# A change to a kernel

A Trainium2 kernel in Tile. Each change is traced through the code before it is run; then its result is given, and at the end why.

## The inputs

From the reference program:

~~~python
D_MODEL = 1024
BATCH = 1
SEQ = 256
DEPTH = 1
GRID_W = 64
CTX_LEN = 256
N_MIXERS = 3
MIX_SHORTCONV = 0
MIX_HYENA = 1
MIX_ATTN = 2
CONV_W = 3
EPS = 1e-6
HY_ORDER = 2
HY_EMB = 33
HY_BANDS = (HY_EMB - 1) // 2
HY_FILTER_HIDDEN = 64
HY_FAST_DECAY = 0.3
HY_SLOW_DECAY = 1.5
HY_TARGET = 1e-2
HEAD_DIM = 128
N_Q_HEADS = D_MODEL // HEAD_DIM
N_KV_HEADS = 2
Q_PER_KV = N_Q_HEADS // N_KV_HEADS
AXIS_DIM = HEAD_DIM // 2
ROPE_THETA = 10000.0
Q_BLOCK = 128
N_EXPERTS = 16
EC_CAPACITY_FACTOR = 2
D_EXPERT = D_MODEL
POOL_WIDTH = D_MODEL // 2
POOL_WINDOWS = (2, 4, 8, 16)
POOL_GROUPS = len(POOL_WINDOWS)
POOL_GROUP_DIM = POOL_WIDTH // POOL_GROUPS
HEAD_DIM_2 = 64
ATTN_WIDTH = D_MODEL - POOL_WIDTH
ATTN_HEADS = ATTN_WIDTH // HEAD_DIM_2
MIX_WIDTH = POOL_WIDTH + ATTN_WIDTH
MOBA_BLOCK = 256
MOBA_TOPK = 3
Q_CHUNK = 128
MEM_LEN = 256
XATTN_HEADS = 4
XATTN_HEAD_DIM = D_MODEL // XATTN_HEADS
D_FF = 2816
CONV_WIDTH = 3
_drawn_inputs = setup_inputs
def setup_inputs(seed=0):
    out = dict(first_inputs(seed))
    for name, value in second_inputs(seed + 1).items():
        if name != "x":
            out[name + "_2"] = value
    return out
def setup_inputs(seed=0):
    import zlib
    import numpy as np
    out = dict(_drawn_inputs(seed))
    spreads = {}
    factors = {'ada_b': 3.322,
     'norm_g': 3.599,
     'q_norm_g_2': 5.714,
     'k_norm_g_2': 5.043,
     'norm_xattn_g_2': 5.977,
     'norm_mem_g_2': 4.188,
     'xq_norm_g_2': 5.873,
     'xk_norm_g_2': 6.696,
     'conv_b_2': 64.0,
     'pool_scale_2': 8.0,
     'norm_ffn_g_2': 8.0}
    for name, (base, spread) in spreads.items():
        noise = np.random.default_rng([zlib.crc32(name.encode()), seed]).standard_normal(out[name].shape)
        drawn = base * np.exp(spread * noise) if base else spread * noise
        out[name] = jnp.asarray(drawn.astype(out[name].dtype))
    for name, factor in factors.items():
        out[name] = (out[name] * factor).astype(out[name].dtype)
    return out
~~~

## The kernel

This version passes the check below. Parts that the changes do not touch are left out, as marked.

~~~python
from contextlib import ExitStack
import concourse.bass as bass
import concourse.tile as tile
from concourse import mybir
from concourse._compat import with_exitstack
from concourse.bass import ds, ts
F32 = mybir.dt.float32
F32R = mybir.dt.float32r
BF16 = mybir.dt.bfloat16
AF = mybir.ActivationFunctionType
ALU = mybir.AluOpType
AX = mybir.AxisListType
PSUM = bass.MemoryType.PSUM
P = 128
S = 256
D = 1024
KT = D // P
NE = 16
CAP = 32
DFF = 2816
NF = DFF // P
EPS = 1e-6
POOL_WINDOWS = (2, 4, 8, 16)
VECS = [
# ... lines 25 to 38 left out
VOFF = {}
# ... lines 40 to 43 left out
NVEC = _n
COFF = {"ident": 0, "iota": 128, "cos": 160, "sin": 288, "inv": 416, "mask": 480}
NCONST = 608
class Pipe:
    def __init__(self, lag):
        self.lag = lag
        self.q = []
        self.due = []
    def add(self, prep, pe, post=None):
        got = prep() if prep else None
        self.q.append([pe, post, got])
        if len(self.q) > 1:
            self._ready(self.q[-2])
        while len(self.q) > self.lag:
            self._pop()
    def _ready(self, e):
        if e[2] is not None and e[2][-1] is not None:
            e[2][-1]()
            e[2] = (*e[2][:-1], None)
    def job(self, fn, *a):
        self.add(None, lambda: fn(*a))
    def later(self, n, fn, *a):
        self.due.append([n, fn, a])
    def _pop(self):
        self._ready(self.q[0])
        pe, post, got = self.q.pop(0)
        if got is None:
            pe()
        else:
            pe(*got[:-1])
        due, self.due = self.due, []
        for d in due:
            d[0] -= 1
        self.due = [d for d in due if d[0] > 0]
        if post:
            post()
        for d in due:
            if d[0] <= 0:
                d[1](*d[2])
    def flush(self):
        while self.q:
            self._pop()
        while self.due:
            due, self.due = self.due, []
            for d in due:
                d[1](*d[2])
@with_exitstack
def dit_blocks_kernel(
# ... lines 92 to 113 left out
    outT: bass.AP,
    dbg=None,
):
    nc = tc.nc
    mm = nc.tensor.matmul
    ctx.enter_context(tc.manual_schedule())
    cp = ctx.enter_context(tc.tile_pool(name="cp", bufs=1))
    wr = ctx.enter_context(tc.tile_pool(name="wr", bufs=5))
    sp = ctx.enter_context(tc.tile_pool(name="sp", bufs=3))
    pacc = ctx.enter_context(tc.tile_pool(name="pacc", bufs=4, space=PSUM))
    pb = ctx.enter_context(tc.tile_pool(name="pb", bufs=4, space=PSUM))
    sm = ctx.enter_context(tc.tile_pool(name="sm", bufs=2))
    pipe = Pipe(3)
    vec = cp.tile([P, NVEC], F32, name="vec")
    nc.scalar.dma_start(vec, vecs)
    resid = cp.tile([P, KT, S], F32, name="resid")
    nc.sync.dma_start(resid, xT)
    con = cp.tile([P, 480], F32, name="con")
    nc.scalar.dma_start(con, consts[:, 0:480])
    poolw = cp.tile([P, 4, P], F32, name="poolw")
    qkg = cp.tile([P, 4, 64], F32, name="qkg")
    def V(name, i=0, n=1):
        o = VOFF[name] + i
        return vec[:, o : o + n]
    def C(name, n, i=0):
        o = COFF[name] + i
        return con[:, o : o + n]
    gg = cp.tile([P, 2], F32, name="gg")
    nc.gpsimd.tensor_mul(gg, V("xq_norm_g_2", 0, 2), V("xk_norm_g_2", 0, 2))
    ident = C("ident", P)
    ones = cp.tile([P, 1], F32, name="ones")
    nc.gpsimd.memset(ones, 1.0)
    half = cp.tile([P, 16], F32, name="half")
    nc.gpsimd.memset(half, -0.5)
    identb = cp.tile([P, P], BF16, name="identb")
    nc.gpsimd.tensor_copy(identb, ident)
    maskb = cp.tile([P, P], BF16, name="maskb")
    def actA(n):
        return cp.tile([P, 2, KT, S], F32R, tag="actA", name=n)
    def actB(n):
        return cp.tile([P, 2, KT, S], F32R, tag="actB", name=n)
    def f(ap):
        return ap.bitcast(F32)
    uid = [0]
    def nm(s):
        uid[0] += 1
        return f"{s}_{uid[0]}"
    extra = []
    nload = [0]
    def load(src, pieces=1, cols=False):
        nload[0] += 1
        pool = extra[0] if extra and nload[0] % 6 == 0 else wr
        t = pool.tile([P, 4096], F32, tag=f"w_{pool.name}", name=nm("w"))
        t = t.rearrange("p (a b) -> p a b", b=src.shape[2])[:, 0 : src.shape[1]]
        n = src.shape[2 if cols else 1] // pieces
        for i in range(pieces):
            sl = (slice(None), slice(None), ts(i, n)) if cols else (slice(None), ts(i, n))
            nc.sync.dma_start(t[sl], src[sl])
        return t
    def load_cols(w, c0, pieces=1, cols=False):
        return load(w[:, c0 : c0 + 512].rearrange("(k p) n -> p k n", p=P), pieces, cols)
    def load_rows(w, r0, n=512, pieces=1):
        return load(w[r0 : r0 + n, :].rearrange("(k p) n -> p k n", p=P), pieces)
    def split_w(wap):
        a, b = wap.shape[1], wap.shape[2]
        hi = sp.tile([P, a, b], F32R, tag="whi", name=nm("whi"), bufs=4)
        lo = sp.tile([P, a, b], F32R, tag="wlo", name=nm("wlo"))
        nc.scalar.copy(hi, wap)
        return hi, lo, lambda: nc.vector.tensor_sub(lo, wap, f(hi))
    def bank(pool, n="b"):
        return pool.tile([P, 512], F32, tag=pool.name, name=nm(n))
    def products(ps, hi, lo, act, ks, k0, first, last, **kw):
        for part in (ks[:-1], ks[-1:]):
            for k in part:
                mm(ps, hi[:, k], act[:, 0, k0 + k], start=(first and k == ks[0]), stop=False, **kw)
                mm(ps, hi[:, k], act[:, 1, k0 + k], start=False, stop=False, **kw)
            for k in part:
                mm(ps, lo[:, k], act[:, 0, k0 + k], start=False, stop=(last and k == ks[-1]), **kw)
    def proj_chan(w, act, post, pool=None):
        pool = pool or pb
        box = []
        def pe(hi, lo):
            box.append(bank(pool)[:, 0:S])
            products(box[0], hi, lo, act, range(KT), 0, True, True)
        pipe.add(lambda: split_w(w), pe, lambda: post(box[0]))
    def proj_part(w, act, banks, ms, k0, post=None):
        n = w.shape[1]
        out = lambda m: banks[m % 4][:, ts(m // 4, S)]
        def pe(hi, lo):
            for i, m in enumerate(ms):
                products(
                    out(m), hi[:, :, ts(i, P)], lo[:, :, ts(i, P)], act, range(n), k0, k0 == 0 and m < 4, k0 + n == KT, skip_group_check=True
                )
        def fin():
            for m in ms:
                post(m, out(m))
        pipe.add(lambda: split_w(w), pe, fin if post else None)
    def proj_tok(w, act, post, pool=None):
        pool = pool or pb
        pss = []
        def piece(k2):
            def pe(hi, lo):
                if k2 == 0:
                    pss.extend(bank(pool) for _ in range(2))
                for i in range(2):
                    k = 2 * k2 + i
                    for t in range(2):
                        mm(pss[t], act[:, 0, k, ts(t, P)], hi[:, i], start=(k == 0), stop=False)
                        mm(pss[t], act[:, 1, k, ts(t, P)], hi[:, i], start=False, stop=False)
                for i in range(2):
                    k = 2 * k2 + i
                    for t in range(2):
                        mm(pss[t], act[:, 0, k, ts(t, P)], lo[:, i], start=False, stop=(k == KT - 1))
            def fin():
                if k2 == KT // 2 - 1:
                    for t in range(2):
                        post(t, pss[t])
            pipe.add(lambda: split_w(w[:, 2 * k2 : 2 * k2 + 2]), pe, fin)
        return [lambda k2=k2: piece(k2) for k2 in range(KT // 2)]
    def square(src):
        sq = sm.tile([P, S], F32, tag="sq", name=nm("sq"))
        nc.scalar.activation(sq, src, AF.Square)
        return sq
    def add_square(total, src, first):
        if first:
            nc.scalar.activation(total, src, AF.Square)
        else:
            nc.gpsimd.tensor_add(total, total, square(src))
    def sum_sq(ssp, sq, first=True, last=True):
        for t in range(2):
            mm(ssp[:, t : t + 1], sq[:, ts(t, P)], ones, start=(first and t == 0), stop=last, skip_group_check=True)
    def rstd_of(ss, scale, n):
        a = sm.tile([P, n], F32, tag=f"rs_a{n}", name=nm("rsa"))
        nc.vector.tensor_scalar(a, ss, scale, EPS, ALU.mult, ALU.add)
        r = sm.tile([P, n], F32, tag=f"rs_r{n}", name=nm("rsr"))
        nc.gpsimd.tensor_tensor(r, a, half[:, 0:n], ALU.pow)
        return r
    def bcast_cols(ps, r):
        for t in range(2):
            mm(ps[:, ts(t, P)], r[:, t : t + 1].to_broadcast([P, P]), ident, start=True, stop=True)
    def rstd_bcast(r):
        ps = bank(pb)
        bcast_cols(ps[:, 0:S], r)
        rb = sm.tile([P, S], F32, tag="rb", name=nm("rb"), bufs=1)
        nc.vector.tensor_copy(rb, ps[:, 0:S])
        return rb
    def split_act(act, k, src):
        nc.scalar.copy(act[:, 0, k], src)
        nc.vector.tensor_sub(act[:, 1, k], src, f(act[:, 0, k]))
    def split_scaled(act, k, src, col):
        nc.scalar.activation(act[:, 0, k], src, AF.Copy, scale=col)
        def low():
            nc.vector.scalar_tensor_tensor(act[:, 1, k], src, col, f(act[:, 0, k]), ALU.mult, ALU.subtract)
        return low
    mcol = cp.tile([P, 48], F32, name="mcol")
    siluc = cp.tile([P, 8], F32, name="siluc")
# ... lines 270 to 272 left out
    mo = moe.enter_context(tc.tile_pool(name="mo", bufs=1))
    with (
        tc.tile_pool(name="pa", bufs=1) as pa,
        tc.tile_pool(name="pa2", bufs=2) as pa2,
        tc.tile_pool(name="wx", bufs=1) as wx,
    ):
        extra.append(wx)
        def ada_load(g, q, pieces=1):
            return load(ada_w[256 * q : 256 * q + 256, 2048 * g : 2048 * g + 2048].rearrange("(k p) n -> p k n", p=P), pieces)
        ada_ps = {}
        rows = {}
        def ada_piece(g, q, w):
# ... lines 285 to 296 left out
            if q == 3:
                rows[g] = pa2.tile([P, 512], F32, tag="rows", name=nm("rows"), bufs=1)
                nc.vector.tensor_copy(rows[g], ada_ps[g])
        def ada_turn(g):
            tp = bank(pacc, "adat")
            for b in range(4):
                nc.tensor.transpose(tp[:, ts(b, P)], rows[g][:, ts(b, P)], ident)
            nc.vector.tensor_add(
                mcol[:, 16 * g : 16 * g + 16].rearrange("p (j b) -> p j b", b=4),
                tp.rearrange("p (b j r) -> p j b r", b=4, j=4)[:, :, :, 0],
                V("ada_b", 16 * g, 16).rearrange("p (j b) -> p j b", b=4),
            )
        w_ada = [ada_load(0, q, 1 + q // 3) for q in range(4)]
        w_c0 = load_cols(sc_w_in, 1024, pieces=4, cols=True)
        mask = pa.tile([P, P], F32, name="mask")
        rtr = pa.tile([P, KT, NE], F32, name="rtr")
        xn = f(actB("xn")[:, 0])
        tot = pa2.tile([P, S], F32, tag="tot", name="tot0")
        for k in range(KT):
            add_square(tot, resid[:, k], k == 0)
        ada_piece(0, 0, w_ada[0])
        ssp = bank(pb, "ss")
        sum_sq(ssp, tot)
        ada_piece(0, 1, w_ada[1])
# ... lines 321 to 326 left out
        gm = pa.tile([P, 8], F32, name="gm1")
        nc.vector.scalar_tensor_tensor(gm, mcol[:, SC1 : SC1 + 8], 1.0, V("norm_g", 0, 8), ALU.add, ALU.mult)
        h = actA("h")
        def norm1():
            tt = {}
            for k in range(KT + 2):
                if k < KT:
                    nc.scalar.activation(h[:, 0, k], xn[:, k], AF.Identity, scale=gm[:, k : k + 1], bias=mcol[:, SH1 + k : SH1 + k + 1])
                    tt[k] = pa2.tile([P, S], F32, tag="ht", name=nm("ht"), bufs=3)
                    nc.gpsimd.tensor_scalar(tt[k], xn[:, k], gm[:, k : k + 1], mcol[:, SH1 + k : SH1 + k + 1], ALU.mult, ALU.add)
                if k >= 2:
                    nc.vector.tensor_sub(h[:, 1, k - 2], tt[k - 2], f(h[:, 0, k - 2]))
# ... lines 339 to 341 left out
        def post_c(m, ps):
            cs[m] = pa2.tile([P, S], F32, tag="c", name=nm("c"), bufs=4)
            nc.scalar.copy(cs[m], ps)
        pads = [pa.tile([P, S + 2], F32, name=f"pad{i}") for i in range(2)]
# ... lines 346 to 348 left out
        def post_v(m, ps):
            p = pads[m % 2]
            nc.vector.tensor_mul(p[:, 1 : S + 1], cs[m], ps)
            y = pa2.tile([P, S], F32, tag="y", name=nm("y"), bufs=4)
            nc.vector.tensor_scalar_mul(y, p[:, 0:S], V("sc_conv", m))
            for j in range(1, 3):
                nc.vector.scalar_tensor_tensor(y, p[:, j : j + S], V("sc_conv", 8 * j + m), y, ALU.mult, ALU.add)
            ys[m] = y
        def post_b(m, ps):
            if not z:
                z.append(actB("z"))
            zt = pa2.tile([P, S], F32, tag="zt", name=nm("zt"))
            nc.vector.tensor_mul(zt, ys[m], ps)
            split_act(z[0], m, zt)
        gm2 = pa.tile([P, 8], F32, name="gm2")
        rg = pa.tile([P, KT, NE], F32, name="rg")
        lbias = pa.tile([P, NE], F32, name="lbias")
        tot = pa2.tile([P, S], F32, tag="tot", name="tot1")
        psums = {}
        def post_lat(m, ps):
            nc.vector.scalar_tensor_tensor(resid[:, m], ps, mcol[:, G1 + m : G1 + m + 1], resid[:, m], ALU.mult, ALU.add)
            if m < KT - 1:
                add_square(tot, resid[:, m], m == 0)
            else:
                psums["sq"] = square(resid[:, m])
        def lat_logits(m):
            if m == 0:
                psums["lg"] = bank(pacc, "lg")
            for t in range(2):
                mm(
                    psums["lg"][:, ts(t, NE)],
                    resid[:, m, ts(t, P)],
                    rg[:, m],
                    start=(m == 0 and t == 0),
                    stop=(m == KT - 1),
                    skip_group_check=True,
                )
        def router_gain():
            nc.vector.scalar_tensor_tensor(gm2, mcol[:, SC2 : SC2 + 8], 1.0, V("norm_g", 8, 8), ALU.add, ALU.mult)
            nc.vector.tensor_mul(rg, rtr, gm2.rearrange("p (k e) -> p k e", e=1).to_broadcast([P, KT, NE]))
            lb = bank(pacc, "lb")
            for k in range(KT):
                mm(lb[:, 0:NE], mcol[:, SH2 + k : SH2 + k + 1].to_broadcast([P, P]), rtr[:, k], start=(k == 0), stop=(k == KT - 1))
            nc.vector.tensor_copy(lbias, lb[:, 0:NE])
            nc.gpsimd.tensor_copy(maskb, mask)
        def lat_end():
            psums["ss"] = bank(pacc, "ss")
            sum_sq(psums["ss"], tot, True, False)
            sum_sq(psums["ss"], psums["sq"], False, True)
        n = 0
        for hf in range(2):
            for c0, post in ((1024, post_c), (2048, post_v), (0, post_b)):
                w = load_cols(sc_w_in, c0 + 512 * hf) if n else w_c0
                wa = ada_load((n - 1) // 4 + 1, (n - 1) % 4) if n else None
                for i in range(4):
                    m = 4 * hf + i
                    proj_chan(w[:, :, ts(i, P)], h, lambda ps, m=m, post=post: post(m, ps))
                    if n == 0 and i == 0:
                        norm1()
                        nc.scalar.dma_start(mask, consts[:, 480:608])
                        nc.scalar.dma_start(rtr, router.rearrange("(k p) e -> p k e", p=P))
                    if wa is not None and i == 2:
                        pipe.job(ada_piece, (n - 1) // 4 + 1, (n - 1) % 4, wa)
                        if n == 5:
                            pipe.job(ada_turn, 1)
                n += 1
        w_so = [load_cols(sc_w_out, 0)]
        wa = [ada_load(2, 1), ada_load(2, 2)]
        w_so.append(load_cols(sc_w_out, 512))
        wa.append(ada_load(2, 3))
        for m in range(KT):
            proj_chan(w_so[m // 4][:, :, ts(m % 4, P)], z[0], lambda ps, m=m: post_lat(m, ps))
            if m in (0, 2, 4):
                pipe.job(ada_piece, 2, 1 + m // 2, wa[m // 2])
            if m == 5:
                pipe.add(None, lambda: ada_turn(2), router_gain)
            if m == 6:
                for i in range(4):
                    pipe.job(lat_logits, i)
        for i in range(4, KT):
            pipe.job(lat_logits, i)
        pipe.job(lat_end)
        pipe.flush()
        extra.clear()
        if dbg: dbg("lat1", resid)
        rc = rstd_of(psums["ss"][:, 0:2], 1.0 / D, 2)
        logit = pa.tile([P, 2, NE], F32, name="logit")
        for t in range(2):
            nc.vector.scalar_tensor_tensor(logit[:, t], psums["lg"][:, ts(t, NE)], rc[:, t : t + 1], lbias, ALU.mult, ALU.add)
        rbp = bank(pb)
        bcast_cols(rbp[:, 0:S], rc)
        mx = pa.tile([P, 2], F32, name="mx")
        nc.vector.reduce_max(mx, logit, axis=AX.X)
        nmx = pa.tile([P, 2], F32, name="nmx")
        nc.vector.tensor_scalar_mul(nmx, mx, -1.0)
        rb = sm.tile([P, S], F32, tag="rb", name=nm("rb"), bufs=1)
        nc.vector.tensor_copy(rb, rbp[:, 0:S])
        ex = pa.tile([P, 2, NE], F32, name="ex")
        sums = pa.tile([P, 2], F32, name="sums")
        for t in range(2):
            nc.scalar.activation(ex[:, t], logit[:, t], AF.Exp, bias=nmx[:, t : t + 1], accum_out=sums[:, t : t + 1])
        rsum = pa.tile([P, 2], F32, name="rsum")
        nc.vector.reciprocal(rsum, sums)
        aff = mo.tile([P, 2, NE], F32, name="aff")
        for t in range(2):
            nc.vector.tensor_scalar_mul(aff[:, t], ex[:, t], rsum[:, t : t + 1])
        at_ps = bank(pb, "at")
        for t in range(2):
            nc.tensor.transpose(at_ps[0:NE, ts(t, P)], aff[:, t], ident)
        cur = pa2.tile([NE, S], F32, tag="cur", name="cur0")
# ... lines 459 to 461 left out
        for k in range(KT):
            t = pa2.tile([P, S], F32, tag="ht", name=nm("ht"), bufs=3)
            nc.gpsimd.tensor_mul(t, resid[:, k], rb)
            nc.scalar.activation(h2[:, k], t, AF.Identity, scale=gm2[:, k : k + 1], bias=mcol[:, SH2 + k : SH2 + k + 1])
        for q in range(2):
            for t in range(2):
                tp = bank(pb, "tp")
                for i in range(4):
                    nc.tensor.transpose(tp[:, ts(i, P)], h2[:, 4 * q + i, ts(t, P)], ident)
                nc.scalar.copy(h2t[:, t, ts(q, 512)], tp)
        for r in range(CAP // 8):
            m8 = pa.tile([NE, 8], F32, name=f"m8_{r}")
            nc.vector.max(m8, cur)
            nxt = pa2.tile([NE, S], F32, tag="cur", name=f"cur{r + 1}")
            nc.vector.match_replace(nxt, m8, cur, -1.0)
            cur = nxt
        sel = pa.tile([NE, S], F32, name="sel")
        nc.vector.tensor_scalar(sel, cur, 0.0, None, ALU.is_lt)
        cs_ = pa.tile([NE, S], F32, name="cs_")
        nc.vector.tensor_tensor_scan(cs_, sel, sel, 0.0, ALU.add, ALU.bypass)
        nc.vector.tensor_mul(cs_, cs_, sel)
        sl_ps = bank(pacc, "sl")
        for t in range(2):
            nc.tensor.transpose(sl_ps[:, ts(t, NE)], cs_[:, ts(t, P)], ident[0:NE, 0:NE])
        slot = pa.tile([P, 2, NE], F32, name="slot")
        nc.vector.tensor_copy(slot.rearrange("p t e -> p (t e)"), sl_ps[:, 0 : 2 * NE])
        if dbg: dbg("slot", slot); dbg("aff", aff)
        onehot = [mo.tile([P, 2, 4, CAP], F32, name=f"onehot{i}") for i in range(4)]
# ... lines 490 to 497 left out
    mx = moe.enter_context(tc.tile_pool(name="mx", bufs=1))
    xs = [mx.tile([P, KT, 4 * CAP], F32, name=f"xs{i}") for i in range(4)]
    def gather(q):
        for k4 in range(2):
            ps = bank(pb, "gx")
            for i in range(4):
                for t in range(2):
# ... lines 505 to 516 left out
    def mem_norm():
        w = load(memT)
        ssm = bank(pb, "ssm")
        for k in range(KT):
            sum_sq(ssm, square(w[:, k]), k == 0, k == KT - 1)
        mrb = rstd_bcast(rstd_of(ssm[:, 0:2], 1.0 / D, 2))
        m_act.append(actB("m_act"))
        for k in range(KT):
            nc.vector.scalar_tensor_tensor(w[:, k], w[:, k], V("norm_mem_g_2", k), mrb, ALU.mult, ALU.mult)
            split_act(m_act[0], k, w[:, k])
    def mem_keys(q):
        if q == 0:
            kvt[0] = cp.tile([P, 2, KT, S], F32, tag="actA", name="kvt")
        xkT = kvt[0][:, 0]
        w = load_cols(w_xkv, 512 * q)
        def post_xk(m, ps):
            nc.vector.tensor_scalar_mul(xkT[:, m], ps, gg[:, m % 2 : m % 2 + 1])
            sqk[m] = square(ps)
        def norm(head):
            ssk = bank(pb, "ssk")
            for i in range(2):
                sum_sq(ssk, sqk[2 * head + i], i == 0, i == 1)
            r = rstd_of(ssk[:, 0:2], 1.0 / 256, 2)
            bp = bank(pb, "bk")[:, 0:S]
            bcast_cols(bp, r)
            for i in range(2):
                nc.vector.tensor_mul(xkT[:, 2 * head + i], xkT[:, 2 * head + i], bp)
# ... lines 544 to 550 left out
    def mem_values(q):
        xv = kvt[0][:, 1].rearrange("p k s -> p (k s)").rearrange("p (t d) -> p t d", t=2)
        w = load_cols(w_xkv, 1024 + 512 * q)
        for j in proj_tok(w, m_act[0], lambda t, ps: nc.scalar.copy(xv[:, t, ts(q, 512)], ps)):
            j()
        pipe.flush()
    def gathers():
        for q in range(1, 4):
            gather(q)
# ... lines 560 to 565 left out
    with tc.tile_pool(name="pe", bufs=2) as pe:
        acc = [bank(pacc, "acc") for _ in range(4)]
        for e in range(NE):
            q4, e4 = e // 4, e % 4
            stp = bank(pb, "stp")
            rep = pe.tile([P, 2, P], F32, tag="rep", name=nm("rep"))
# ... lines 572 to 593 left out
            st = pe.tile([P, S], F32R, tag="st", name=nm("st"))
            nc.vector.tensor_copy(st, stp[:, 0:S])
            gcol = pe.tile([P, 1], F32, tag="gcol", name=nm("gcol"))
            nc.vector.tensor_copy(gcol, stp[:, S : S + 1])
            sil = pe.tile([P, 256], F32, tag="sil", name=nm("sil"))
            nc.scalar.activation(sil, gu[:, 0], AF.Silu)
            hid = pe.tile([P, 256], F32, tag="hid", name=nm("hid"))
# ... lines 601 to 604 left out
            hT = pe.tile([P, 256], F32, tag="hT", name=nm("hT"))
            nc.vector.tensor_copy(hT, tp[:, 0:256])
            yp = bank(pb, "yp")
            for hf in range(2):
                wt = load_rows(w_downe[e], 512 * hf, pieces=4 if e == NE - 1 and hf else 1)
                for i in range(4):
                    k = 4 * hf + i
                    for j in range(4):
                        mm(
                            yp[32 * j : 32 * j + 32, 0:256],
                            hT[:, (k % 2) * P + (k // 2) * CAP : (k % 2) * P + (k // 2) * CAP + CAP],
                            wt[:, i, ts(j, 256)],
                            start=(k == 0),
                            stop=(k == KT - 1),
                        )
            y = [pe.tile([P, 256], F32R, tag=f"y{i}", name=nm("y")) for i in range(2)]
            nc.scalar.activation(y[0], yp[:, 0:256], AF.Copy, scale=gcol)
            nc.vector.scalar_tensor_tensor(y[1], yp[:, 0:256], gcol, f(y[0]), ALU.mult, ALU.subtract)
            for j in range(4):
                for c2 in range(2):
                    for i in range(2):
                        mm(
                            acc[j][:, ts(c2, 256)],
                            y[i][32 * j : 32 * j + 32, ts(c2, P)],
                            st[32 * j : 32 * j + 32, :],
                            start=(e == 0 and c2 == 0 and i == 0),
                            stop=(e == NE - 1 and i == 1),
                            skip_group_check=True,
                        )
            if e in beside:
# ... lines 635 to 639 left out
    tp_ = tl.enter_context(tc.tile_pool(name="tp", bufs=1))
    def actC(n):
        return tp_.tile([P, 2, KT, S], F32R, tag="actC", name=n)
    rcb = {}
    totals = {}
    def finish_latent(key, act, gain):
        totals[key] = tp_.tile([P, S], F32, tag="tot", name=f"tot_{key}")
        low = []
        def post(m, ps):
            if key == "mix":
                nc.vector.scalar_tensor_tensor(resid[:, m], ps, mcol[:, G2 + m : G2 + m + 1], resid[:, m], ALU.mult, ALU.add)
            else:
                nc.vector.tensor_add(resid[:, m], ps, resid[:, m])
            low.append(split_scaled(act, m, resid[:, m], V(gain, m)))
            if m:
                low.pop(0)()
            add_square(totals[key], resid[:, m], m == 0)
            if m == KT - 1:
                low.pop(0)()
        return post
    def latent_rstd(key):
        ssp = bank(pb, "ss")
        sum_sq(ssp, totals[key])
        rcb[key] = rstd_of(ssp[:, 0:2], 1.0 / D, 2)
    with tc.tile_pool(name="mi", bufs=1) as px, tc.tile_pool(name="mi2", bufs=2) as px2:
        cosg = px.tile([P, 2, 2, 64], F32, name="cosg")
        sing = px.tile([P, 2, 2, 64], F32, name="sing")
# ... lines 667 to 669 left out
        qT = px.tile([P, 4, S], F32, name="qT")
        kT = px.tile([P, 4, S], F32, name="kT")
        vt = px.tile([P, 2, 512], F32, name="vt")
        wk = load_cols(w_in, 1024, pieces=4)
        wq, wv, wu = (load_cols(w_in, c) for c in (512, 1536, 0))
        def hd(ap):
            return ap.rearrange("p (h d) -> p h d", d=64)
        def big(n):
            return px2.tile([P, 512], F32, tag="big", name=nm(n), bufs=5)
        xg = actB("xg")
        post_moe = finish_latent("mix", xg, "norm_mix_g_2")
        def lat2(m):
            post_moe(m, acc[m // 2][:, ts(m % 2, 256)])
        def rstd_mix_b():
            rcb["b"] = rstd_bcast(rcb["mix"])
        turned = {}
        def post_qk(which, t, ps):
# ... lines 687 to 690 left out
            ss = px2.tile([P, 8], F32, tag="ss8", name=nm("ss8"))
            cb = cosg[:, t, which].rearrange("p (h d) -> p h d", h=1)
            sb = sing[:, t, which].rearrange("p (h d) -> p h d", h=1)
            box = []
            def norm():
                nc.vector.reduce_sum(ss, hd(t1), axis=AX.X)
                box.append(rstd_of(ss, 1.0 / 64, 8))
            def rope():
                nc.vector.tensor_mul(hd(raw), hd(raw), box[0].rearrange("p (h d) -> p h d", d=1).to_broadcast([P, 8, 64]))
                t2 = big("t2")
                nc.gpsimd.tensor_mul(hd(t2)[:, :, 0:32], hd(raw)[:, :, 32:64], sb[:, :, 0:32].to_broadcast([P, 8, 32]))
                nc.gpsimd.tensor_mul(hd(t2)[:, :, 32:64], hd(raw)[:, :, 0:32], sb[:, :, 32:64].to_broadcast([P, 8, 32]))
                nc.vector.tensor_mul(hd(t1), hd(raw), cb.to_broadcast([P, 8, 64]))
                box.append(t2)
            def fin():
                nc.vector.tensor_add(t1, t1, box[1])
                turned[which, t] = t1
            pipe.later(1, norm)
            pipe.later(2, rope)
            pipe.later(3, fin)
        def turn_qk(which, t):
            tp = bank(pb, "qkT")
            for i in range(4):
                nc.tensor.transpose(tp[:, ts(i, P)], turned[which, t][:, ts(i, P)], ident)
            nc.scalar.copy((kT if which else qT)[:, :, ts(t, P)], tp.rearrange("p (i n) -> p i n", i=4))
        kj = proj_tok(wk, xg, lambda t, ps: pipe.later(1, post_qk, 1, t, ps))
        qj = proj_tok(wq, xg, lambda t, ps: post_qk(0, t, ps), pool=pacc)
        vj = proj_tok(wv, xg, lambda t, ps: nc.scalar.activation(vt[:, t], ps, AF.Copy, scale=rcb["mix"][:, t : t + 1]), pool=pacc)
        pooled = {}
        def post_u(g, ps):
            win = POOL_WINDOWS[g]
            u = px2.tile([P, 16 + S], F32, tag="u", name=nm("u"), bufs=4)
# ... lines 723 to 726 left out
            while step < win:
                n = px2.tile([P, 16 + S], F32, tag="win", name=nm("win"))
# ... lines 729 to 732 left out
            nc.gpsimd.tensor_mul(s[:, 16:32], s[:, 16:32], C("inv", 16, 16 * g))
            nc.gpsimd.tensor_scalar(s[:, 32:], s[:, 32:], 1.0 / win, None, ALU.mult)
            nc.gpsimd.tensor_sub(u[:, 16:], s[:, 16:], u[:, 16:])
            pooled[g] = u[:, 16:]
        cat = actC("cat")
        def pool_mix(g):
            ps = bank(pb, "pool")[:, 0:S]
            mm(ps, poolw[:, g], pooled[g], start=True, stop=True)
            pipe.later(1, split_scaled(cat, g, ps, V("pool_scale_2", g)))
        st_ = {}
        def scores(hp):
            sps = [bank(pacc, "s") for _ in range(2)]
            for t in range(2):
                for i in range(2):
                    o = sps[i][:, P * t : P * t + P * (t + 1)]
                    mm(o, qT[ts(i, 64), hp, ts(t, P)], kT[ts(i, 64), hp, 0 : P * (t + 1)], start=True, stop=False, skip_group_check=True)
                for i in range(2):
                    mm(sps[i][:, 2 * P * t : 2 * P * t + P], identb, maskb, start=False, stop=True, skip_group_check=True)
            mxs = px2.tile([P, 4], F32, tag="mxs", name=nm("mxs"))
            for i in range(2):
# ... lines 753 to 756 left out
            sums = px2.tile([P, 4], F32, tag="sums", name=nm("sums"))
# ... lines 758 to 763 left out
        def diag(hp):
            pr, sums = st_[hp]
            nc.vector.reciprocal(sums, sums)
            dg = px2.tile([P, 4, P], F32, tag="dg", name=nm("dg"), bufs=1)
            for c in range(4):
                nc.vector.tensor_scalar_mul(dg[:, c], ident, sums[:, c : c + 1])
            st_[hp] = pr, dg
        def turn_p(hp):
            pr, dg = st_[hp]
            st_[hp] = []
            for i in range(2):
                tp = bank(pb, "pT")
                for b in range(3):
                    mm(tp[:, ts(b, P)], pr[i][:, ts(b, P)], dg[:, 2 * i + (b > 0)], start=True, stop=True)
                pT = big("pT")
                if i:
                    nc.scalar.copy(pT[:, 0 : 3 * P], tp[:, 0 : 3 * P])
                else:
                    nc.vector.tensor_copy(pT[:, 0 : 3 * P], tp[:, 0 : 3 * P])
                st_[hp].append(pT)
        def weigh(hp):
            o_ps = bank(pb, "o")
            for i in range(2):
                h0 = 128 * hp + 64 * i
                mm(o_ps[ts(i, 64), 0:S], vt[:, 0, h0 : h0 + 64], st_[hp][i][:, 0:S], start=True, stop=False, skip_group_check=True)
            for i in range(2):
                h0 = 128 * hp + 64 * i
                mm(o_ps[ts(i, 64), P:S], vt[:, 1, h0 : h0 + 64], st_[hp][i][:, S : S + P], start=False, stop=True, skip_group_check=True)
            split_act(cat, 4 + hp, o_ps[:, 0:S])
        def uj(g):
            proj_chan(wu[:, :, ts(g, P)], xg, lambda ps: post_u(g, ps))
        job = pipe.job
        for k2 in range(4):
            kj[k2]()
            lat2(2 * k2)
            lat2(2 * k2 + 1)
        job(latent_rstd, "mix")
        if dbg: dbg("lat2", resid)
        qj[0]()
# ... lines 803 to 830 left out
        job(weigh, 1)
        xg2 = actB("xg2")
        post_wo = finish_latent("x", xg2, "norm_xattn_g_2")
        w_o = [load_cols(w_out, 512 * q) for q in range(2)]
        wo_acc = [bank(pacc, "woa") for _ in range(4)]
        def wo(m, k0):
            proj_part(w_o[m // 4][:, k0 : k0 + 4, ts(m % 4, P)], cat, wo_acc, [m], k0, post_wo if k0 else None)
        job(pool_mix, 1)
        job(turn_p, 2)
# ... lines 840 to 855 left out
    with tc.tile_pool(name="cx", bufs=1) as px, tc.tile_pool(name="cx2", bufs=2) as px2:
        for m in range(3, KT):
            wo(m, 4)
        if dbg: pipe.flush(); dbg("lat3", resid)
        rc2 = px.tile([P, 2], F32, name="rc2")
        xqT = px.tile([P, KT, S], F32, name="xqT")
        scq = px.tile([P, 4, 2], F32, name="scq")
        def rstd_x():
            latent_rstd("x")
            nc.vector.tensor_mul(rc2, rcb["x"], rcb["x"])
        def post_xq(m, ps):
            nc.vector.tensor_copy(xqT[:, m], ps)
            if m % 2 == 0:
                sqk[m // 2] = px2.tile([P, S], F32, tag="sqk", name=nm("sqk"))
            add_square(sqk[m // 2], ps, m % 2 == 0)
        def xq_sums(head):
            ssq = bank(pb, "ssq")
            sum_sq(ssq, sqk[head])
            t = px2.tile([P, 2], F32, tag="t2", name=nm("t2"))
            nc.vector.tensor_mul(t, ssq[:, 0:2], rc2)
            r = rstd_of(t, 1.0 / 256, 2)
            pipe.later(1, lambda: nc.vector.scalar_tensor_tensor(scq[:, head], r, 1.0 / 16, rcb["x"], ALU.mult, ALU.mult))
        def xscores(head):
            sps = bank(pb, "xs").rearrange("p (t n) -> p t n", t=2)
            for t in range(2):
                for i in range(2):
                    mm(sps[:, t], xqT[:, 2 * head + i, ts(t, P)], xkT[:, 2 * head + i], start=(i == 0), stop=(i == 1))
            mxs = px2.tile([P, 2], F32, tag="mxs", name=nm("mxs"))
            nc.vector.reduce_max(mxs, sps, axis=AX.X)
            nc.vector.scalar_tensor_tensor(mxs, mxs, -1.0, scq[:, head], ALU.mult, ALU.mult)
            pr = px2.tile([P, 2, S], F32, tag="pr", name=nm("pr"))
            sums = px2.tile([P, 2], F32, tag="sums", name=nm("sums"))
            for t in range(2):
                c = slice(t, t + 1)
                nc.scalar.activation(pr[:, t], sps[:, t], AF.Exp, bias=mxs[:, c], scale=scq[:, head, c], accum_out=sums[:, c])
            def norm():
                nc.vector.reciprocal(sums, sums)
                dg = px2.tile([P, 2, P], F32, tag="dg", name=nm("dg"))
                for t in range(2):
                    nc.vector.tensor_scalar_mul(dg[:, t], ident, sums[:, t : t + 1])
                st_[head] = pr, dg
            pipe.later(1, norm)
        def xturn(head):
            pr, dg = st_[head]
            tp = bank(pb, "xpT")
            for b in range(2):
                for t in range(2):
                    mm(tp[:, b * S + t * P : b * S + t * P + P], pr[:, t, ts(b, P)], dg[:, t], start=True, stop=True)
            pT = px2.tile([P, 2, S], F32, tag="pT", name=nm("pT"))
            nc.scalar.copy(pT.rearrange("p b s -> p (b s)"), tp)
            st_[head] = pT
        def xweigh(head):
            for i in range(2):
                o_ps = bank(pb, "xo")[:, 0:S]
                for b in range(2):
                    mm(o_ps, xv[:, b, 256 * head + P * i : 256 * head + P * i + P], st_[head][:, b], start=(b == 0), stop=(b == 1))
                split_act(oact, 2 * head + i, o_ps)
        oact = actC("oact")
        w_q = [load_cols(w_xq, 512 * q) for q in range(2)]
        def xq(m):
            proj_chan(w_q[m // 4][:, :, ts(m % 4, P)], xg2, lambda ps: post_xq(m, ps))
        xq(0)
        xq(1)
        job(rstd_x)
        xq(2)
        job(xq_sums, 0)
        xq(3)
        job(xscores, 0)
        xq(4)
        job(xq_sums, 1)
        xq(5)
        job(xturn, 0)
        job(xscores, 1)
        xq(6)
        job(xq_sums, 2)
        job(xweigh, 0)
        xq(7)
        job(xturn, 1)
        job(xscores, 2)
        w_o2 = [load_cols(w_xo, 512 * q) for q in range(2)]
        xo_acc = [bank(pacc, "xoa") for _ in range(4)]
        xg3 = actB("xg3")
        post_xo = finish_latent("f", xg3, "norm_ffn_g_2")
        def xo(m):
            proj_part(w_o2[m // 4][:, 0:4, ts(m % 4, P)], oact, xo_acc, [m], 0)
        def xo4(q, k0):
            proj_part(w_o2[q][:, k0 : k0 + 2], oact, xo_acc, range(4 * q, 4 * q + 4), k0, post_xo if k0 == 6 else None)
        job(xweigh, 1)
        job(xq_sums, 3)
        xo(0)
        xo(1)
        job(xscores, 3)
        job(xturn, 2)
        xo(2)
        xo(3)
        xo(4)
        job(xweigh, 2)
        job(xturn, 3)
        xo(5)
        xo(6)
        xo(7)
        job(xweigh, 3)
        xo4(0, 4)
        xo4(1, 4)
        xo4(0, 6)
    with tc.tile_pool(name="fp", bufs=2) as fp:
        xo4(1, 6)
        if dbg: pipe.flush(); dbg("lat4", resid)
        acc = None
        cvs = {}
        hds = {}
        def rstd_f_b():
            rcb["fb"] = rstd_bcast(rcb["f"])
        def post_up(fi, a, ps):
            if a == 0:
                cvs[fi] = fp.tile([P, 2, S], F32, tag="cv", name=nm("cv"), bufs=3)
            cv = cvs[fi]
            ch = a * NF + fi
            u = fp.tile([P, S], F32, tag="u", name=nm("u"), bufs=3)
            nc.vector.tensor_mul(u, ps, rcb["fb"])
            nc.scalar.activation(cv[:, a], u, AF.Identity, scale=V("conv_w_2", 88 + ch), bias=V("conv_b_2", ch))
            def taps():
                nc.vector.scalar_tensor_tensor(cv[:, a, 1:S], u[:, 0 : S - 1], V("conv_w_2", 44 + ch), cv[:, a, 1:S], ALU.mult, ALU.add)
                nc.vector.scalar_tensor_tensor(cv[:, a, 2:S], u[:, 0 : S - 2], V("conv_w_2", ch), cv[:, a, 2:S], ALU.mult, ALU.add)
                if a == 0:
                    nc.scalar.activation(cv[:, 0], cv[:, 0], AF.Silu)
                else:
                    nc.vector.tensor_mul(cv[:, 0], cv[:, 0], cv[:, 1])
                    hds[fi] = fp.tile([P, 2, 1, S], F32R, tag="hd", name=nm("hd"), bufs=4)
                    split_act(hds[fi], 0, cv[:, 0])
            pipe.later(1, taps)
        def down_pe(fi, hi, lo):
            h_ = hds[fi]
            for m in range(8):
                o = acc[m // 2][:, ts(m % 2, 256)]
                mm(o, hi[:, m], h_[:, 0, 0], start=(fi == 0 and m % 2 == 0), stop=False, skip_group_check=True)
                mm(o, hi[:, m], h_[:, 1, 0], start=False, stop=False, skip_group_check=True)
                mm(o, lo[:, m], h_[:, 0, 0], start=False, stop=(fi == NF - 1), skip_group_check=True)
        wds = {}
        def down(fi):
            if fi % 4 == 0:
                wds[fi // 4] = load_rows(w_down, P * fi, min(512, DFF - P * fi))
            pipe.add(
                lambda: split_w(wds[fi // 4][:, fi % 4].rearrange("p (m n) -> p m n", m=8)),
                lambda hi, lo: down_pe(fi, hi, lo),
            )
        for fi in range(NF):
            if fi % 2 == 0:
                t = wr.tile([P, 4096], F32, tag="w_wr", name=nm("w"))
                wt = t.rearrange("p (k n) -> p k n", k=KT)
                for a in range(2):
                    nc.sync.dma_start(
                        wt[:, :, ts(a, 256)],
                        w_up[:, a * DFF + P * fi : a * DFF + P * fi + 256].rearrange("(k p) n -> p k n", p=P),
                    )
            for a in range(2):
                c0 = a * 256 + (fi % 2) * P
                def post(ps, fi=fi, a=a):
                    if fi:
                        post_up(fi, a, ps)
                    else:
                        pipe.later(3 - 2 * a, post_up, fi, a, ps)
                proj_chan(wt[:, :, c0 : c0 + P], xg3, post)
                if fi == 0:
                    job((latent_rstd, rstd_f_b)[a], *(("f",) if a == 0 else ()))
            if fi == 1:
                acc = [bank(pacc, "facc") for _ in range(4)]
            if fi >= 2:
                down(fi - 2)
        down(NF - 2)
        down(NF - 1)
        pipe.flush()
        for m in range(KT):
            o = fp.tile([P, S], F32, tag="o", name=nm("o"), bufs=8)
            nc.vector.tensor_add(o, acc[m // 2][:, ts(m % 2, 256)], resid[:, m])
            (nc.sync if m % 2 else nc.scalar).dma_start(outT[ts(m, P), :], o)
def _constants():
    import numpy as np
    con = np.zeros((P, NCONST), np.float32)
    con[:, 0:128] = np.eye(P, dtype=np.float32)
    q, k = np.arange(P)[:, None], np.arange(P)[None, :]
    con[:, 480:608] = np.where(k <= q, 0.0, -1e30)
    con[:, 128:160] = np.arange(1, CAP + 1, dtype=np.float32)
    inv = np.float32(10000.0) ** (-np.arange(32, dtype=np.float32) / np.float32(32))
    ang = np.arange(S, dtype=np.float32)[:, None] * inv[None, :]
    cos, sin = np.cos(ang), np.sin(ang)
    for t in range(2):
        sl = slice(P * t, P * t + P)
        con[:, 160 + 64 * t : 224 + 64 * t] = np.concatenate([cos[sl], cos[sl]], 1)
        con[:, 288 + 64 * t : 352 + 64 * t] = np.concatenate([-sin[sl], sin[sl]], 1)
    for g, w in enumerate(POOL_WINDOWS):
        con[:, 416 + 16 * g : 432 + 16 * g] = 1.0 / np.minimum(np.arange(16) + 1, w)
    return con
def _prepare(inputs):
    import numpy as np
    a = {k: np.asarray(v) for k, v in inputs.items()}
    cols = lambda v: np.ascontiguousarray(v).reshape(-1, P).T
    tr = lambda x: np.ascontiguousarray(x[0].T.reshape(KT, P, S).transpose(1, 0, 2))
    qg, kg = a["q_norm_g_2"][0], a["k_norm_g_2"][0]
    swap = lambda g: np.concatenate([g[32:], g[:32]])
    return {
        "xT": tr(a["x"]),
        "memT": tr(a["mem_2"]),
        "vecs": np.ascontiguousarray(np.concatenate([cols(a[n]) for n, _ in VECS], axis=1)),
        "consts": _constants(),
        "qk_g": np.stack([qg, kg, swap(qg), swap(kg)])[None],
        "ada_w": a["ada_w"][0],
        "sc_w_in": a["sc_w_in"][0],
# ... lines 1064 to 1077 left out
def kernel(**inputs):
# ... lines 1079 to 1081 left out
    arrays = _prepare(inputs)
    nc = bacc.Bacc("TRN2", target_bir_lowering=False, num_devices=1)
    args = [
        nc.dram_tensor(f"in_{n}", v.shape, mybir.dt.from_np(v.dtype), kind="ExternalInput").ap() for n, v in arrays.items()
    ]
    out = nc.dram_tensor("outT", (D, S), F32, kind="ExternalOutput").ap()
    with tile.TileContext(nc) as tc:
        dit_blocks_kernel(tc, *args, out)
    r = run_bass_kernel_spmd(nc, [{f"in_{n}": v for n, v in arrays.items()}], core_ids=[0])
    return np.ascontiguousarray(r.results[0]["outT"].T)[None]
~~~

## The check

Each version is built for the chip and then run in the instruction-level simulator with its race detector on. The run must end, and the outputs must be finite and agree with the reference within bounds. A version can fail by a data race, a semaphore race, a deadlock, NaN or inf, wrong values, a read of memory that it has not written, or a refusal by the build. The simulator fills memory that was never written with NaN and refuses most reads of bytes that still belong to an earlier tile. Tile gives a tile its slot at its first write; tiles of one tag take their slots in the order in which the code first writes them, while other ready work may be reordered; a deadlock over slots is found when the kernel is built. The race detector takes semaphore waits and drains, with what follows from them, as order. Queue order serves between TensorE's matmuls and transposes, except in the row-tile case below; on another engine it does not order a compute instruction's write after an earlier compute instruction's read, whatever the distance. It also counts as data races, when nothing orders them, two engines on one PSUM bank and 32-partition quadrant, reads included; two matmuls from different row tiles of one tiling mode into one bank and quadrant; and two Pool instructions in which different Q7 cores both read or both write the same 16 partitions, the cores being counted from each operand's start partition. A wait on an engine's compute instruction covers its earlier compute instructions. Most reads of SBUF or PSUM bytes last written under another tensor's name are refused, padding included.

## Change 1, to the kernel above

~~~diff
--- before.py
+++ after.py
@@ -182,20 +182,31 @@
         return hi, lo, lambda: nc.vector.tensor_sub(lo, wap, f(hi))
     def bank(pool, n="b"):
         return pool.tile([P, 512], F32, tag=pool.name, name=nm(n))
-    def products(ps, hi, lo, act, ks, k0, first, last, **kw):
-        for part in (ks[:-1], ks[-1:]):
+    def products(ps, hi, lo, act, ks, k0, first, last, parts=(0, 1), **kw):
+        for i in parts:
+            part = (ks[:-1], ks[-1:])[i]
             for k in part:
                 mm(ps, hi[:, k], act[:, 0, k0 + k], start=(first and k == ks[0]), stop=False, **kw)
                 mm(ps, hi[:, k], act[:, 1, k0 + k], start=False, stop=False, **kw)
             for k in part:
                 mm(ps, lo[:, k], act[:, 0, k0 + k], start=False, stop=(last and k == ks[-1]), **kw)
-    def proj_chan(w, act, post, pool=None):
-        pool = pool or pb
-        box = []
+    held = []
+    def proj_chan(w, act, post, hold=False):
         def pe(hi, lo):
-            box.append(bank(pool)[:, 0:S])
-            products(box[0], hi, lo, act, range(KT), 0, True, True)
-        pipe.add(lambda: split_w(w), pe, lambda: post(box[0]))
+            ps = bank(pb)[:, 0:S]
+            args = ps, hi, lo, act, range(KT), 0, True, True
+            products(*args, parts=(0,))
+            held.append((args, post))
+        def fin():
+            while not hold and held:
+                held.pop(0)()
+        def pe_all(hi, lo):
+            pe(hi, lo)
+            if not hold:
+                for i, (args, p) in enumerate(held):
+                    products(*args, parts=(1,))
+                    held[i] = lambda p=p, ps=args[0]: p(ps)
+        pipe.add(lambda: split_w(w), pe_all, fin)
     def proj_part(w, act, banks, ms, k0, post=None):
         n = w.shape[1]
         out = lambda m: banks[m % 4][:, ts(m // 4, S)]
@@ -913,7 +924,7 @@
         oact = actC("oact")
         w_q = [load_cols(w_xq, 512 * q) for q in range(2)]
         def xq(m):
-            proj_chan(w_q[m // 4][:, :, ts(m % 4, P)], xg2, lambda ps: post_xq(m, ps))
+            proj_chan(w_q[m // 4][:, :, ts(m % 4, P)], xg2, lambda ps: post_xq(m, ps), hold=m == 0)
         xq(0)
         xq(1)
         job(rstd_x)
@@ -926,12 +937,6 @@
         xq(5)
         job(xturn, 0)
         job(xscores, 1)
-        xq(6)
-        job(xq_sums, 2)
-        job(xweigh, 0)
-        xq(7)
-        job(xturn, 1)
-        job(xscores, 2)
         w_o2 = [load_cols(w_xo, 512 * q) for q in range(2)]
         xo_acc = [bank(pacc, "xoa") for _ in range(4)]
         xg3 = actB("xg3")
@@ -940,7 +945,13 @@
             proj_part(w_o2[m // 4][:, 0:4, ts(m % 4, P)], oact, xo_acc, [m], 0)
         def xo4(q, k0):
             proj_part(w_o2[q][:, k0 : k0 + 2], oact, xo_acc, range(4 * q, 4 * q + 4), k0, post_xo if k0 == 6 else None)
+        xq(6)
+        job(xq_sums, 2)
+        job(xweigh, 0)
+        job(xturn, 1)
+        job(xscores, 2)
         job(xweigh, 1)
+        xq(7)
         job(xq_sums, 3)
         xo(0)
         xo(1)
@@ -948,10 +959,10 @@
         job(xturn, 2)
         xo(2)
         xo(3)
+        job(xweigh, 2)
         xo(4)
-        job(xweigh, 2)
+        xo(5)
         job(xturn, 3)
-        xo(5)
         xo(6)
         xo(7)
         job(xweigh, 3)
@@ -971,7 +982,7 @@
                 cvs[fi] = fp.tile([P, 2, S], F32, tag="cv", name=nm("cv"), bufs=3)
             cv = cvs[fi]
             ch = a * NF + fi
-            u = fp.tile([P, S], F32, tag="u", name=nm("u"), bufs=3)
+            u = fp.tile([P, S], F32, tag="u", name=nm("u"), bufs=4)
             nc.vector.tensor_mul(u, ps, rcb["fb"])
             nc.scalar.activation(cv[:, a], u, AF.Identity, scale=V("conv_w_2", 88 + ch), bias=V("conv_b_2", ch))
             def taps():
@@ -1011,19 +1022,22 @@
             for a in range(2):
                 c0 = a * 256 + (fi % 2) * P
                 def post(ps, fi=fi, a=a):
-                    if fi:
+                    n = {(0, 0): 3, (0, 1): 3, (1, 0): 1}.get((fi, a))
+                    if n:
+                        pipe.later(n, post_up, fi, a, ps)
+                    else:
                         post_up(fi, a, ps)
-                    else:
-                        pipe.later(3 - 2 * a, post_up, fi, a, ps)
-                proj_chan(wt[:, :, c0 : c0 + P], xg3, post)
-                if fi == 0:
-                    job((latent_rstd, rstd_f_b)[a], *(("f",) if a == 0 else ()))
+                proj_chan(wt[:, :, c0 : c0 + P], xg3, post, hold=fi == 0 and a == 0)
+                if fi == 0 and a:
+                    job(latent_rstd, "f")
+                if fi == 1 and a == 0:
+                    job(rstd_f_b)
             if fi == 1:
                 acc = [bank(pacc, "facc") for _ in range(4)]
-            if fi >= 2:
-                down(fi - 2)
-        down(NF - 2)
-        down(NF - 1)
+            if fi >= 3:
+                down(fi - 3)
+        for fi in range(NF - 3, NF):
+            down(fi)
         pipe.flush()
         for m in range(KT):
             o = fp.tile([P, S], F32, tag="o", name=nm("o"), bufs=8)
~~~

### Trace

1. Hunks in diff order.
 - `products` gains `parts=(0, 1)`, selecting between `ks[:-1]` and `ks[-1:]`.
 - `proj_chan` loses `pool`, gains `hold`, and uses a shared list `held`. It touches `pb` banks and the tags `whi` (4 bufs) and `wlo` (3 bufs).
 - `xq` passes `hold=m == 0`.
 - The block from `xq(6)` to `job(xscores, 2)` moves below the `w_o2`, `xo_acc`, `xg3` set-up. `xq(7)`, `xweigh` and `xturn` change places, which touches `wr`, `pacc`, `actB`, `sqk`, `pr`, `pT`.
 - `u` in `fp` goes from 3 to 4 bufs.
 - In the feed-forward, the `post` delays become 3, 3, 1. `latent_rstd` follows the second projection, `rstd_f_b` follows the third, and `down` lags by 3.

2. `products` defaults. `proj_part` passes eight positionals and `skip_group_check`, so `parts` stays (0, 1) and the matmul order is the old one. `proj_chan` builds eight positionals: `ps, hi, lo, act, range(KT), 0, True, True`. With `parts=(0,)`, k = 0..6 runs and `start` falls on k = 0. With `parts=(1,)`, k = 7 runs and `stop` falls on the last `lo`. Each group is complete once both parts run. No printed caller passes `pool`; part of `mem_keys` is unseen.

3. `held` by hand. The held entry runs part 0 and appends `(args, post)`; its `fin` does nothing. The next entry appends its own pair, runs part 1 for both, and replaces each element by a no-argument lambda with bound `p` and `ps`. Then `held.pop(0)()` runs both posts in order. `_pop` calls `pe` and `post` back to back, so no other entry sees half-converted elements. A non-held entry alone does part 0, part 1, post. Each group has its own bank, so the second `start` cannot clear the first group's bits: the Trainium skill's PSUM page limits the clear to one 2 KiB bank on the written quadrants.

4. Do `hi`/`lo` of the held entry survive? The pops lag the adds by three. In the cross-attention the entries are W5, W6, W7, X0, X1, Jr, X2, S0, X3, C0, X4. Adding X2 pops X0; adding S0 pops X1, which is the last reader of `hi`/`lo` of X0. The fourth `whi` after X0 is X4, whose prep comes later. The third `wlo` after X0 is X3, made ready when C0 is added, also later. In the feed-forward the entries are Dd, P00, P01, Jf, P10, Jfb, P11, P20. Adding Jfb pops P01. `hi` of P20 and `lo` of P11 (readied when P20 is added) reuse P00's slots, both after that pop. No wait points forward.

5. Reordered cross-attention, pop order: X5, T0, C1, X6, S2, W0, T1, C2, W1, X7, S3, o0, o1, C3, T2, o2, o3, W2, o4, o5, T3, o6, o7, W3.
 - S2 needs channels 4 and 5: posted by X4 and X5. S3 needs X6 and X7: both earlier.
 - `sqk[3]` is first written at X6 and takes the slot of `sqk[1]`, read by S1 before X6.
 - A `later(1)` called from a job's `pe` runs at the end of that same pop, because the due list is taken after `pe`. So `st_[3]` and the diagonal exist after C3, and `scq[3]` exists after S3.
 - `pr` has two slots: C2 follows T0, and C3 follows T1.
 - `pT` has two slots: T2 follows W0, and T3 follows W1.
 - `xo(m)` reads `oact` k = 0..3, written by W0 and W1, both before o0. `xo4(.., 4)` reads head 2, written by W2. `xo4(.., 6)` follows W3.

6. Does moving the set-up hurt? `actB("xg3")` is only called earlier; its first write is in `post_xo`, after X7's last read of `xg2`. `totals["f"]` and `xo_acc` likewise get their slots at first write. The `w_o2` loads keep their place among the `wr` tiles: ..., `wu`, `w_o` 0, `w_o` 1, `w_q` 0, `w_q` 1, `w_o2` 0, `w_o2` 1. With five slots they reuse those of `wu` and `w_o` 0, whose preps are already issued. `w_q` 1, still to be read by X6 and X7, stays.

7. Feed-forward delays. In P01's pop both fi = 0 posts queue `post_up` with n = 3, after that pop's due list is taken. Jf brings them to 2, 2. P10 brings them to 1, 1, then its own post adds (1,0) with n = 1. In Jfb, `pe` sets `rcb["fb"]` first; then all three reach 0 and run after it. P11 posts directly. So every read of `rcb["fb"]` follows its write.

8. Can the `pb` banks deadlock here? First writes in order: P00, P01, `ss` of Jf, P10, then the bank in `rstd_bcast`. That is a fifth bank while P00, P01 and P10 wait for `post_up`, which itself needs the fifth bank's result. The `ss` bank is the way out: `nc.vector.tensor_scalar(a, ss, scale, EPS, ...)` in `rstd_of` is its only reader and is issued in Jf. Tile releases a tile once all its accessors are done and takes slots from a free pool, so the fifth bank gets the slot of `ss`. A strict rotation would instead ask for P00's slot and cycle. The free-pool rule closes this, and it stays the point of most risk. By P11 the posts of P00, P01 and P10 are issued, so banks are free again.

9. `u` and `cv`. Jfb's pop writes u00, u01, u10 and schedules their taps for the P11 pop. There `post_up(1, 1)` writes u11 before those taps run: four live, four slots. P20 writes the next `u` after taps 00, 01 and 10 were issued. `cv` live: 0 and 1, then 2 at P20; `cv` 3 at P30 takes slot 0, finished by taps 01 in P11's pop. The extra 1 KiB is small: `fp` holds about 26 KiB (6 + 4 + 8 + 8), below the printed tiles of `mi`/`mi2` (over 30 KiB), which sit beside the same outer pools.

10. `down` with lag 3. At fi = 3 D0 is added after P31. `hds[0]` is written in P11's pop, `hds[1]` in P20's, `hds[2]` in P30's, and `hds[3]` in D0's after `down_pe(0)`. `hds[4]` is written in D1's pop, after D0 freed a slot, so four bufs suffice. Last trip: fi = 21 adds D18, then the loop adds 19, 20, 21; all 22 chunks are covered and `stop` falls on fi = 21. `wds[5]` is loaded at fi = 20 with 256 rows, indices 0 and 1 used. The `wr` order is up0, up2, wd0, up4, up6, wd1, up8, up10. up10 reuses up4, whose last prep is that of P51 at fi = 5.

11. Races. The held matmuls are plain full-array matmuls on TensorE, and other engines meet their banks only through tile accesses that Tile semaphores. `acc` is first written by D0, after `post_xo` read `xo_acc`. No new operand reaches GpSimd from PSUM.

12. Weighing: ordering, slots, coverage and operands all close on printed lines. The riskiest new access is the `rstd_bcast` bank with three `pb` banks pending, closed by the `tensor_scalar` read in `rstd_of` that frees `ss`. If slots rotated strictly, a build-time deadlock would be met first. The forecast is that the version passes.

Verdict before the run: it passes the check (chance of passing: 84 in 100).

### Result

The version passed the check.

## Why change 1 passed

A near version deadlocked:

~~~text
DeadlockException: Deadlock detected!
Tile u_941_6582 (needed by I-6583, InstTensorTensor from kernel.py::986) is waiting for a slot of tag 'u' of pool 'fp' (bufs=3); all of that tag's slots are held by u_934_6543, u_935_6546, u_937_6550.
Tile w_1006_7095 (needed by I-7096, InstDMACopy from kernel.py::1018) is waiting for a slot of tag 'w_wr' of pool 'wr' (bufs=5); all of that tag's slots are held by w_1002_7059, w_925_6501, w_949_6636, w_954_6673, w_980_6886.
If the tiles on a line above must be live at the same time, raise bufs= for their tag or give some of them another tag.
  line 1102, in kernel: with tile.TileContext(nc) as tc:
~~~

From that version to this one:

~~~diff
--- before.py
+++ after.py
@@ -938,10 +938,4 @@
         job(xturn, 0)
         job(xscores, 1)
-        xq(6)
-        job(xq_sums, 2)
-        job(xweigh, 0)
-        xq(7)
-        job(xturn, 1)
-        job(xscores, 2)
         w_o2 = [load_cols(w_xo, 512 * q) for q in range(2)]
         xo_acc = [bank(pacc, "xoa") for _ in range(4)]
@@ -952,14 +946,20 @@
         def xo4(q, k0):
             proj_part(w_o2[q][:, k0 : k0 + 2], oact, xo_acc, range(4 * q, 4 * q + 4), k0, post_xo if k0 == 6 else None)
+        xq(6)
+        job(xq_sums, 2)
+        job(xweigh, 0)
+        job(xturn, 1)
+        job(xscores, 2)
+        job(xweigh, 1)
+        xq(7)
+        job(xq_sums, 3)
         xo(0)
-        job(xweigh, 1)
-        job(xq_sums, 3)
         xo(1)
-        xo(2)
         job(xscores, 3)
         job(xturn, 2)
+        xo(2)
         xo(3)
+        job(xweigh, 2)
         xo(4)
-        job(xweigh, 2)
         xo(5)
         job(xturn, 3)
@@ -983,5 +983,5 @@
             cv = cvs[fi]
             ch = a * NF + fi
-            u = fp.tile([P, S], F32, tag="u", name=nm("u"), bufs=3)
+            u = fp.tile([P, S], F32, tag="u", name=nm("u"), bufs=4)
             nc.vector.tensor_mul(u, ps, rcb["fb"])
             nc.scalar.activation(cv[:, a], u, AF.Identity, scale=V("conv_w_2", 88 + ch), bias=V("conv_b_2", ch))
~~~

The place nearest to breaking is the SBUF tag `u` in `fp`. The delays 3, 3 and 1 make `post_up` for (0,0), (0,1) and (1,0) all fall due in the pop of `rstd_f_b`. Each writes a `u` and queues its `taps` by `pipe.later(1, taps)`. In the next pop, that of projection (1,1), `_pop` calls `post()` before it runs the due list, so `nc.vector.tensor_mul(u, ps, rcb["fb"])` writes a fourth `u` while the three earlier ones still await their `taps`. Those later VectorE instructions are the last reads that free the slots. Hence four tiles are live, and `bufs=4` holds them.

The near version differs there only in `bufs=3`. Its message says so: `u_941_6582`, needed by an InstTensorTensor, waits while `u_934_6543`, `u_935_6546` and `u_937_6550` hold every slot. The names fit (1,1) against (0,0), (0,1) and (1,0). The line on `w_wr` is likely the jam behind it: a later weight load finds five tiles whose readers cannot proceed. The deciding rules are the order inside `_pop` and `tc.manual_schedule()`, which makes each engine issue in the order written, from the code, and a slot given at first write, from the check's rules. The near version never became a program.

On a chip. No chip run of this version is shown, and a pass in the simulator leaves that open.

The trace in hindsight. The forecast was right, and step 9 decided it: "four live, four slots", with u11 written before the taps of the other three; the message confirms that count by showing three holders and a fourth waiting. Step 12 ranked the `rstd_bcast` bank as the main risk; the pass settles that doubt of step 8 for the builder, since the bank of `ss` is free by then, and the near version's message names no `pb` tile. The same pass settles the reordered slots of `pr`, `pT` and `sqk` in step 5 and the lagged `down` in step 10. Step 5 leaned partly on `xscores` and step 2 left part of `mem_keys` unseen.

To carry over. When a change delays several posts into one pop of a software pipeline, count the tiles first written before the deferred readers of the earlier ones are issued, including the post that runs ahead of the due list, and compare with the tag's `bufs`.
